# A change to a kernel

A Trainium2 kernel in Tile. Each change is traced through the code before it is run; then its result is given, and at the end why.

## The inputs

From the reference program:

~~~python
D_MODEL = 1024
BATCH = 1
SEQ = 512
DEPTH = 1
CHUNK = 128
A_GROUPS = 8
A_WIDTH = 1024
A_GROUP_DIM = A_WIDTH // A_GROUPS
N_HEADS = 8
N_KV_HEADS = 2
HEAD_DIM = 128
IDX_HEADS = 8
IDX_DIM = 64
TOPK_MAX = 256
Q_BLOCK = 128
ROPE_THETA = 500000.0
ROT_DIM = HEAD_DIM // 4
IDX_ROT_DIM = IDX_DIM // 4
D_FF = -(-8 * D_MODEL // (3 * 256)) * 256
EPS = 1e-6
NEG_INF = -1e30
IN_SIZES = (A_WIDTH, A_WIDTH, N_HEADS * HEAD_DIM, N_KV_HEADS * HEAD_DIM,
            N_KV_HEADS * HEAD_DIM, IDX_HEADS * IDX_DIM, IDX_DIM, IDX_HEADS,
            D_MODEL, D_MODEL)
IN_COLS = sum(IN_SIZES)
kernel_name = "hybrid_gated_gmlp_dsa_block"
_drawn_inputs = setup_inputs
def setup_inputs(seed: int = 0) -> dict:
    key = jax.random.key(seed)
    ks = jax.random.split(key, 24)
    f32 = jnp.float32
    nrm = lambda k_, shape, scale: jax.random.normal(k_, shape, f32) * scale
    d = D_MODEL
    x = jax.random.normal(ks[0], (BATCH, SEQ, d), f32)
    c = jax.random.normal(ks[1], (BATCH, d), f32)
    offset = jax.random.randint(ks[2], (BATCH, 1), 0, 1024, dtype=jnp.int32)
    positions = offset + jnp.arange(SEQ, dtype=jnp.int32)[None, :]
    return {
        "x": x,
        "c": c,
        "positions": positions,
        "w_ada": nrm(ks[3], (DEPTH, d, 6 * d), 0.5 * d ** -0.5),
        "b_ada": nrm(ks[4], (DEPTH, 6 * d), 0.02),
        "norm1_g": 1.0 + nrm(ks[5], (DEPTH, d), 0.02),
        "w_in": nrm(ks[6], (DEPTH, d, IN_COLS), d ** -0.5),
        "gmlp_ln_g": 1.0 + nrm(ks[7], (DEPTH, A_WIDTH), 0.02),
        "gmlp_ln_b": nrm(ks[8], (DEPTH, A_WIDTH), 0.02),
        "gmlp_w_s": nrm(ks[9], (DEPTH, A_GROUPS, CHUNK, CHUNK), 0.5 * CHUNK ** -0.5),
        "gmlp_b_s": 1.0 + nrm(ks[10], (DEPTH, A_GROUPS, CHUNK), 0.02),
        "idx_k_ln_g": 1.0 + nrm(ks[11], (DEPTH, IDX_DIM), 0.02),
        "idx_k_ln_b": nrm(ks[12], (DEPTH, IDX_DIM), 0.02),
        "w_proj_a": nrm(ks[13], (DEPTH, A_WIDTH, d), A_WIDTH ** -0.5),
        "w_proj_b": nrm(ks[14], (DEPTH, N_HEADS * HEAD_DIM, d), (N_HEADS * HEAD_DIM) ** -0.5),
        "w_out": nrm(ks[15], (DEPTH, d, d), d ** -0.5),
        "norm2_g": 1.0 + nrm(ks[16], (DEPTH, d), 0.02),
        "w_ffn_in": nrm(ks[17], (DEPTH, d, 2 * D_FF), d ** -0.5),
        "w_ffn_out": nrm(ks[18], (DEPTH, D_FF, d), D_FF ** -0.5),
        "final_norm_g": 1.0 + nrm(ks[19], (d,), 0.02),
    }
def setup_inputs(seed=0):
    import zlib
    import numpy as np
    out = dict(_drawn_inputs(seed))
    spreads = {}
    factors = {'b_ada': 2.858,
     'norm1_g': 8.0,
     'gmlp_ln_g': 8.0,
     'gmlp_ln_b': 8.0,
     'gmlp_b_s': 8.0,
     'idx_k_ln_g': 8.0,
     'idx_k_ln_b': 8.0,
     'norm2_g': 8.0,
     'final_norm_g': 2.837}
    for name, (base, spread) in spreads.items():
        noise = np.random.default_rng([zlib.crc32(name.encode()), seed]).standard_normal(out[name].shape)
        drawn = base * np.exp(spread * noise) if base else spread * noise
        out[name] = __import__('jax').numpy.asarray(drawn.astype(out[name].dtype))
    for name, factor in factors.items():
        out[name] = (out[name] * factor).astype(out[name].dtype)
    return out
~~~

## The kernel

This version passes the check below. Parts that the changes do not touch are left out, as marked.

~~~python
import math
from collections import deque
from contextlib import ExitStack
import concourse.bass as bass
import concourse.tile as tile
from concourse import mybir
from concourse._compat import with_exitstack
F32 = mybir.dt.float32
F32R = mybir.dt.float32r
I32 = mybir.dt.int32
AF = mybir.ActivationFunctionType
OP = mybir.AluOpType
AX = mybir.AxisListType
S = 512
D = 1024
DFF = 2816
# ... lines 17 to 23 left out
def block_kernel(ctx: ExitStack, tc: tile.TileContext, x, positions, w_ada, b_ada, w_in,
                 gmlp_ln_g, gmlp_ln_b, gmlp_w_s, gmlp_b_s, w_proj_a, w_proj_b,
                 w_out, w_ffn_in, w_ffn_out, final_norm_g, small, consts, out):
    nc = tc.nc
    T, V, A, P, SY = nc.tensor, nc.vector, nc.scalar, nc.gpsimd, nc.sync
    ctx.enter_context(tc.manual_schedule())
    base = ctx.enter_context(tc.tile_pool(name="base", bufs=1))
    psum = ctx.enter_context(tc.tile_pool(name="psum", bufs=1, space=bass.MemoryType.PSUM))
    x, out = x[0], out[0]
    w_ada, w_in, w_ffn_in, w_ffn_out = w_ada[0], w_in[0], w_ffn_in[0], w_ffn_out[0]
    w_pa, w_pb, w_o = w_proj_a[0], w_proj_b[0], w_out[0]
    def bank(k, name="bank"):
        return psum.tile([128, 512], F32, name=name, tag=f"b{k}", bufs=1)
    def f(ap):
        return ap.bitcast(F32)
    def rows_bcast(vec, n):
        return bass.AP(tensor=vec.tensor, offset=vec.offset, ap=[[0, 128], [1, n]])
    def mm3(o, wl, rl, start, stop, **kw):
        (wh, wlo), (rh, rlo) = wl, rl
        T.matmul(o, wh, rh, start=start, stop=False, **kw)
# ... lines 44 to 50 stand in the diff
        stream.append(dict(kind="w", src=src, kts=kts, c0=c0, n=n, lo=lo or V, where=where))
        wseq.append(len(stream) - 1)
        return len(stream) - 1
    def add_m(dma, fn, early=False, mid=True):
        stream.append(dict(kind="m", fn=fn, dma=dma, early=early, mid=mid and not early))
        return len(stream) - 1
    def issue(i):
        e = stream[i]
        if e["kind"] == "m" and e["early"]:
            k = mrot[0]
            mrot[0] += 1
            raw = s2pair(k % 8, F32).rearrange("p a n -> p (a n)")
        elif e["kind"] == "m" and e["mid"]:
            raw = mid.tile([128, 1024], F32, name="mraw", tag="A2", bufs=1)
        else:
            raw = base.tile([128, 1024], F32, name="raw", tag="raw", bufs=RAWB)
        e["raw"] = raw
        if e["kind"] == "m":
            e["dma"](raw)
            return
        k0, nk, n = e["kts"][0], len(e["kts"]), e["n"]
        src = e["src"][k0 * 128:(k0 + nk) * 128, :]
        e["view"] = lambda t: t[:, :nk * n].rearrange("p (j n) -> p j n", j=nk)
        v = e["view"](raw)
        o = 0
        for c0, cn in (e["c0"] if isinstance(e["c0"], tuple) else ((e["c0"], n),)):
            SY.dma_start(v[:, :, o:o + cn], src[:, c0:c0 + cn].rearrange("(j p) n -> p j n", p=128))
            o += cn
    def prep(i):
        e = stream[i]
        if e["kind"] == "m":
            e["fn"](e["raw"])
            return
        m = len(e["kts"]) * e["n"]
        if e["where"] is None:
            hi = base.tile([128, 1024], F32R, name="hi", tag="hi", bufs=3)
            lo = base.tile([128, 1024], F32R, name="lo", tag="lo", bufs=3)
        else:
            t = ffn[0].tile([128, 2, 1024], F32R, name="wx", tag=e["where"], bufs=1)
            hi, lo = t[:, 0], t[:, 1]
        A.activation(hi[:, :m], e["raw"][:, :m], AF.Copy)
        if e["lo"] == "later":
            e["do"] = lambda: V.tensor_sub(lo[:, :m], e["raw"][:, :m], f(hi[:, :m]))
        else:
# ... lines 95 to 103 stand in the diff
                    issue(i)
                elif stream[i]["kind"] == "w" or not stream[i]["mid"]:
                    break
            if st["prep"] > upto:
                break
            prep(st["prep"])
            st["prep"] += 1
    def room(i):
        e = stream[i]
        pend = stream[st["prep"]:i]
        if e["kind"] == "m" and e["early"]:
            return sum(p["kind"] == "m" for p in pend) < 8
        if e["kind"] == "m" and e["mid"]:
            return all(p["kind"] == "w" for p in pend) and len(pend) <= 1
        return sum(p["kind"] == "w" or not (p["early"] or p["mid"]) for p in pend) < RAWB
    def get(i, ahead=2):
        k = wseq.index(i)
        ensure(wseq[min(k + ahead, len(wseq) - 1)])
        return chunk[i]
    cols = base.tile([128, 59], F32, name="cols")
    A.dma_start(cols, small)
# ... lines 125 to 128 left out
    A.activation(cs, cs, AF.Silu)
    freq = cols[:, 58:59]
    cst = base.tile([128, 256], F32, name="cst")
    ident, triu = cst[:, 0:128], cst[:, 128:256]
    mid_stack = ExitStack()
    mid = mid_stack.enter_context(tc.tile_pool(name="mid", bufs=1))
    ffn = []
    def s2pair(k, dt=F32R, name="s2"):
        return base.tile([128, 2, S], dt, name=f"{name}{k}", tag=f"S2_{k}", bufs=1)
# ... lines 138 to 140 left out
    def mac(o, w, j, first):
        if first:
            V.tensor_scalar(o, w, cs[:, j:j + 1], None, op0=OP.mult)
        else:
            V.scalar_tensor_tensor(o, w, cs[:, j:j + 1], o, op0=OP.mult, op1=OP.add)
    def mod_w(u):
# ... lines 147 to 149 left out
        for j0 in range(0, 8, nj):
            def dma(raw, j0=j0):
                v = raw.rearrange("p (j s n) -> p j s n", j=nj, s=2)
                for s in range(2):
                    SY.dma_start(v[:, :, s, :], wa[:, j0:j0 + nj, s * D + k0 * 128:s * D + k0 * 128 + n])
            def fn(raw, j0=j0):
                v = raw.rearrange("p (j s n) -> p j s n", j=nj, s=2)
                for j in range(nj):
                    mac(accw[:, u % 2, :, :n], v[:, j], j0 + j, j0 + j == 0)
            yield dma, fn
    acc = {}
    def mod_sec(sec):
        for half in range(2):
            for q in range(4):
                def dma(raw, half=half, q=q):
                    v = raw.rearrange("p (j n) -> p j n", j=2)
                    SY.dma_start(v, wa[:, 2 * q:2 * q + 2, sec * D + half * 512:sec * D + (half + 1) * 512])
                def fn(raw, half=half, q=q):
                    if q == 0:
                        acc[sec, half] = base.tile([128, 512], F32, name="acc", tag="acc", bufs=2)
                    v = raw.rearrange("p (j n) -> p j n", j=2)
                    for j in range(2):
                        mac(acc[sec, half], v[:, j], 2 * q + j, q == 0 and j == 0)
                    if q == 3:
                        ah = None
                        if sec in (2, 5):
                            ah = t512("ah", F32R)
                            al = base.tile([128, 512], F32R, name="al", tag="acc", bufs=2)
                            V.tensor_copy(ah, acc[sec, half])
                            V.tensor_sub(al, acc[sec, half], f(ah))
                            acc[sec, half] = al
                        sec_done.append((sec, half, tick[0] + 1, ah))
                yield dma, fn
    def group(src, c0, n=256, K=8, mods=None, pool=False, where=None, nm=1, mraw=True):
        ids = []
        for k0 in range(0, K, 4):
            ids.append(add_w(src, list(range(k0, min(K, k0 + 4))), c0, n,
                             P if pool == 2 or pool and k0 % 8 == 0 else V, where.pop(0) if where else None))
            for _ in range(nm):
                m = next(mods, None) if mods is not None else None
                if m is not None:
                    add_m(*m, mid=mods is mm_ and mraw)
        return ids
    W1M, W1 = [], []
    mods1 = [mod_w(u) for u in range(len(UNITS))]
    for c in "00w11w2222w33w33w44w44ww":
        if c == "w":
            W1.append(add_w(w_in, [len(W1)], ((3072, 256), (3584, 512)), 768, "later"))
        else:
            W1M.append(add_m(*next(mods1[int(c)]), True))
    W_Q = [group(w_in, 2048 + 256 * g) for g in range(2)]
    W_VKI = [add_w(w_in, kts, ((3328, 256), (4096, 72)), 328) for kts in ([0, 1, 2], [3, 4, 5], [6, 7])]
    W_Q += [group(w_in, 2048 + 256 * g) for g in range(2, 4)]
    def mods_mid():
        for sec in (2, 3, 4):
            yield from mod_sec(sec)
    mm_ = mods_mid()
    W_AV = [group(w_in, 1024 + 256 * g, pool=True) for g in range(4)]
    W_AU = [group(w_in, 256 * g, pool=2) for g in range(4)]
    W_GA, W_PA = [], []
    for g in range(4):
        W_GA.append(group(w_in, 4168 + 256 * g, mods=mm_, pool=2))
        W_PA.append(group(w_pa, 256 * g, mods=mm_, pool=2))
    W_GB = [group(w_in, 5192 + 256 * g, pool=2) for g in range(4)]
    W_PB = [group(w_pb, 256 * g, pool=True, mods=mm_, mraw=False) for g in range(4)]
    W_O = []
    for n_, (g, k0) in enumerate(((0, 0), (1, 0), (2, 0), (0, 4), (1, 4), (2, 4), (3, 0), (3, 4))):
        W_O.append((g, add_w(w_o, list(range(k0, k0 + 4)), 256 * g, 256, P if n_ == 2 else V,
# ... lines 218 to 229 stand in the diff
    xt = []
    for i in range(4):
        t = base.tile([128, D], F32, name=f"x{i}", tag=f"X{i}", bufs=1)
        SY.dma_start(t, x[i * 128:(i + 1) * 128, :])
        xt.append(t)
        if i == 0:
            SY.dma_start(cst[:, 0:128], consts[:, 0:128])
        if i in (0, 2):
            issue(W1M[i // 2])
    posi = mid.tile([128, 128], I32, name="posi", tag="A0", bufs=1)
    P.dma_start(posi, positions)
    sm = base.tile([128, 64], F32, name="sm")
    mhalf = base.tile([128, 8], F32, name="mhalf")
    ones = mid.tile([128, 128], F32, name="ones", tag="A3", bufs=1)
    onesr = base.tile([128, 128], F32R, name="onesr")
    P.memset(mhalf, -0.5)
    P.memset(ones, 1.0)
    V.tensor_copy(onesr, ones)
    def t512(name, dt=F32):
        return base.tile([128, 512], dt, name=name, tag="t512", bufs=3)
    def rstd(dst, src, n, scale):
        P.tensor_scalar(dst, src, scale, EPS, op0=OP.mult, op1=OP.add)
        P.tensor_tensor(dst, dst, mhalf[:, :n], op=OP.pow)
    def split(hi, lo, src):
        A.activation(hi, src, AF.Copy)
        V.tensor_sub(lo, src, f(hi))
    R = mid.tile([128, 6, 128], F32, name="ropes", tag="A1", bufs=1)
    posf, ang, nh, nl, t0 = R[:, 0], R[:, 1], R[:, 2], R[:, 3], R[:, 4]
    chain = []
    ch = chain.append
    ch(lambda: V.tensor_copy(posf, posi))
    ch(lambda: V.tensor_scalar(ang, posf, freq, None, op0=OP.mult))
    ch(lambda: V.tensor_scalar(nl, ang, float(1.0 / (2 * math.pi)), MAGIC, op0=OP.mult, op1=OP.add))
    ch(lambda: V.tensor_scalar(nl, nl, -MAGIC, None, op0=OP.add))
    ch(lambda: V.tensor_scalar(nh, nl, MAGIC * 2048.0, None, op0=OP.add))
    ch(lambda: V.tensor_scalar(nh, nh, -MAGIC * 2048.0, None, op0=OP.add))
    ch(lambda: V.tensor_sub(nl, nl, nh))
    for pi, which in ((0, nh), (0, nl), (1, nh), (1, nl), (2, nh), (2, nl), (3, nh)):
        ch(lambda pi=pi, which=which: V.scalar_tensor_tensor(ang, which, -TWO_PI[pi], ang, op0=OP.mult, op1=OP.add))
    for cmp, sgn in ((OP.is_gt, -1.0), (OP.is_lt, 1.0)):
        ch(lambda cmp=cmp, sgn=sgn: V.tensor_scalar(t0, ang, -sgn * math.pi, sgn * 2 * math.pi, op0=cmp, op1=OP.mult))
        ch(lambda: V.tensor_add(ang, ang, t0))
    ch(lambda: V.tensor_scalar(ang, ang, 3.1415925, -3.1415925, op0=OP.min, op1=OP.max))
    ch(lambda: V.scalar_tensor_tensor(nl, ang, -1.0, ang, op0=OP.mult, op1=OP.max))
    ch(lambda: V.tensor_scalar(nl, nl, -1.0, math.pi / 2, op0=OP.mult, op1=OP.add))
    sn = mid.tile([128, 4, 128], F32, name="sn", tag="A2", bufs=1)
    tab = {"i": mid.tile([128, 2, S], F32, name="tab_i", tag="G2", bufs=1),
           "q": mid.tile([128, 2, S], F32, name="tab_q", tag="G3", bufs=1)}
    P.memset(tab["i"][:, 0], 1.0)
    P.memset(tab["i"][:, 1], 0.0)
    def sines():
        A.activation(sn[:, 0:3:2], nl[:, None, :].to_broadcast([128, 2, 128]), AF.Sin)
        A.activation(sn[:, 1], ang, AF.Sin, scale=-1.0)
        A.activation(sn[:, 3], ang, AF.Sin)
    def table_dma(b):
        o = slice(b * 128, (b + 1) * 128)
        for h in range(2):
            SY.dma_start(tab["q"][h * 16:(h + 1) * 16, :, o], sn[b * 32:b * 32 + 16, 2 * h:2 * h + 2, :])
            for q in range(2):
                SY.dma_start(tab["i"][q * 64 + h * 8:q * 64 + h * 8 + 8, :, o],
                            sn[b * 32:b * 32 + 16:2, 2 * h:2 * h + 2, :])
    def run_chain(n):
        for _ in range(n):
            if chain:
                chain.pop(0)()
    junk = mid.tile([128, D], F32, name="junk", tag="P1", bufs=1)
    ss1 = sm[:, 0:4]
# ... lines 297 to 303 stand in the diff
            sec, half, t, ah = sec_done[0]
            if t == tick[0] and not flush:
                break
            sec_done.pop(0)
            a = acc[sec, half]
            p = bank(mbank[0], "mod")
            if sec in (2, 5):
                T.matmul(p, onesr, ah, start=True, stop=False)
                T.matmul(p, onesr, a, start=False, stop=True)
                d = gate_b[1 if sec == 2 else 2][:, half * 512:(half + 1) * 512]
                V.tensor_add(d, d, p)
                continue
            for k in range(4):
                T.transpose(p[:, k * 128:(k + 1) * 128], a[:, k * 128:(k + 1) * 128], ident)
            o = slice(half * 4, half * 4 + 4)
            if sec == 3:
                d = Gc[:, 1, 8 + half * 4:12 + half * 4]
                V.tensor_reduce(d, p.rearrange("p (k n) -> p k n", k=4), op=OP.add, axis=AX.X)
                V.tensor_add(d, d, bsh2[:, o])
            else:
                d = Gc[:, 1, half * 4:half * 4 + 4]
                V.tensor_reduce(d, p.rearrange("p (k n) -> p k n", k=4), op=OP.add, axis=AX.X)
                V.tensor_add(d, d, bsc2[:, o])
                V.tensor_mul(d, d, n2c[:, o])
    mbank = [7]
    hT = [(base.tile([128, S], F32R, name=f"h{kt}", tag=f"S1_{kt}", bufs=1),
           base.tile([128, S], F32R, name=f"hl{kt}", tag=f"S1_{8 + kt}", bufs=1)) for kt in range(8)]
    hfs = {}
    G1 = base.tile([128, 2, 8], F32, name="G1")
    def unit_of(kt):
        return next((u for u, (k0, _) in enumerate(UNITS) if k0 == kt), None)
    def stage_M(kt):
        u = unit_of(kt)
        if u is None:
            return None
        nk = UNITS[u][1]
        pm = bank(7, "modS")
# ... lines 341 to 345 left out
    def stage_T(kt):
        pt = bank(6, "xT")
# ... lines 348 to 350 left out
    def stage_G(kt, pm):
        if pm is None:
            return
        nk = UNITS[unit_of(kt)][1]
        o = slice(kt, kt + nk)
# ... lines 356 to 358 left out
    def stage_E(kt, pt):
        g, sh = G1[:, 1, kt:kt + 1], G1[:, 0, kt:kt + 1]
        A.activation(hT[kt][0], pt, AF.Identity, scale=g, bias=sh)
        hf = hfs[kt] = t512("hf")
        A.activation(hf, pt, AF.Identity, scale=g, bias=sh)
    warm = bank(0, "warm")
    for _ in range(30):
        T.matmul(warm[:, :128], ident, ident, start=True, stop=True)
    def norm1(i):
        A.activation(junk, xt[i], AF.Square, accum_out=ss1[:, i:i + 1])
# ... lines 369 to 391 left out
    for kt in range(8):
        hi, lo = chunk[W1[kt]]
# ... lines 394 to 397 left out
        wl = [(hi[:, 0, m * 128:(m + 1) * 128], lo[:, 0, m * 128:(m + 1) * 128]) for m in range(6)]
# ... lines 399 to 472 left out
        for tk in range(4):
            A.activation(kit[:, tk], pv[tk][:, 256:320], AF.Copy)
        for tk in range(4):
# ... lines 476 to 478 left out
        for tk in range(4):
# ... lines 480 to 482 left out
        for tk in range(4):
# ... lines 484 to 486 left out
        for tk in range(4):
# ... lines 488 to 494 left out
        for tk in range(4):
            T.transpose(kp[0][:, tk * 128:(tk + 1) * 128], kin[:, tk], ident)
    def ki_a():
        p = kp[0]
        kr.append(mid.tile([128, S], F32, name="kr", tag="A1", bufs=1))
        A.activation(kr[0], p, AF.Identity, scale=igc, bias=ibc)
# ... lines 501 to 532 left out
        P.affine_select(d, d, pattern=[[-1, 128]], compare_op=OP.is_ge, fill=fill, base=0, channel_multiplier=1)
# ... lines 534 to 546 left out
    def run_bg(us):
        while bg and us > 0:
            cost, fn = bg.popleft()
# ... lines 550 to 552 left out
    def opt_b(ids, K, rhs, banks, evac, per_chunk=None, post=None):
        pb = [bank(b, "pb") for b in banks]
        for i in ids:
            if per_chunk:
                per_chunk()
            hi, lo = get(i)
            kts = stream[i]["kts"]
            for j, kt in enumerate(kts):
                for m in range(2):
                    cc = slice(m * 128, (m + 1) * 128)
                    mm3(pb[m], (hi[:, j, cc], lo[:, j, cc]), rhs[kt], kt == 0, kt == K - 1)
            if i == W_PB[3][-1]:
                ensure(W_O[2][1])
            if i == ids[-1]:
                evac(pb)
            if post:
                post()
            sec_tasks()
    def opt_a_mm(o, tk, hi, lo, kts, lhs, K, first=True):
        for j, kt in enumerate(kts):
# ... lines 573 to 577 left out
    def nbanks():
        GB_[0] ^= 1
        return (0, 1) if GB_[0] else (2, 3)
# ... lines 581 to 607 left out
        for fn in QT.get(s, []):
# ... lines 609 to 616 left out
    def vki():
        pv.extend(bank(b, f"pv{i}") for i, b in enumerate((4, 5, 2, 3)))
        for ci, i in enumerate(W_VKI):
            q_tasks()
            hi, lo = get(i)
            kts = stream[i]["kts"]
# ... lines 623 to 626 left out
    def q_evac(g):
        def ev(pb):
            for m in range(2):
                A.activation(qf[g][:, m], pb[m], AF.Copy)
# ... lines 631 to 658 left out
        bg.append((0.5, lambda i=i: topk_end(i)))
# ... lines 660 to 662 left out
    for g in range(4):
        pb = [bank2(b, "pav") for b in nbanks()]
        for i in W_AV[g]:
# ... lines 666 to 675 left out
            hi, lo = get(i)
# ... lines 677 to 733 left out
    def au_evac(g):
        def ev(pb):
            u = mid.tile([128, 2, S], F32, name="u", tag="A1" if g % 2 else "A0", bufs=1)
            for m in range(2):
                A.activation(u[:, m], pb[m], AF.Gelu_apprx_tanh)
                ub[2 * g + m] = u[:, m]
# ... lines 740 to 743 left out
    AS = {}
# ... lines 745 to 753 left out
    def ga_evac(g):
        def ev(pb):
            sg = sig[g] = mid.tile([128, 2, S], F32, name="sg", tag="A3", bufs=1)
            for m in range(2):
                A.activation(sg[:, m], pb[m], AF.Sigmoid)
        return ev
    def pa_evac(g):
        def ev(pb):
            for m in range(2):
                k = 2 * g + m
                V.tensor_mul(part[k // 4][:, k % 4], pb[m], sig[g][:, m])
# ... lines 765 to 808 left out
    def at_T(u):
        i, hp = aun[u]
        pt, _ = AS["p", u]
        th = mid.tile([128, 4, 2, 128], F32R, name="th", tag="A2", bufs=1)
        tl = mid.tile([128, 4, 2, 128], F32R, name="tl", tag="A3", bufs=1)
        AS["t", u] = (th, tl)
        ev = []
# ... lines 816 to 826 left out
    def at_pv(u):
        i, hp = aun[u]
        th, tl = AS["t", u]
# ... lines 830 to 840 left out
    def gb_part(n):
        for k in range(gbn[0], min(gbn[0] + n, 32)):
            g, kt = divmod(k, 8)
            i = W_GB[g][kt // 4]
            hi, lo = get(i)
            if k % 2 == 0:
                sec_tasks()
            if kt == 0:
                gbp[g] = [bank(b, "pgb") for b in ((0, 1), (7, 0), (1, 7), (0, 1))[g]]
            for m in range(2):
                cc = slice(m * 128, (m + 1) * 128)
                mm3(gbp[g][m], (hi[:, kt % 4, cc], lo[:, kt % 4, cc]), hT[kt], kt == 0, kt == 7)
            if kt == 7:
                for m in range(2):
                    A.activation(gbt[g][:, m], gbp[g][m], AF.Copy)
# ... lines 856 to 860 left out
    for s in range(NU + 3):
        if s >= 3:
            yh, yl, pp = at_pv(s - 3)
            A.activation(yh, pp, AF.Copy)
# ... lines 865 to 868 left out
        if 2 <= s <= NU + 1:
            for o, ol, p in at_T(s - 2):
                A.activation(o, p, AF.Copy)
# ... lines 872 to 879 left out
    for g in range(4):
        A.activation(gbt[g], gbt[g], AF.Sigmoid)
    for i in range(4):
        xt[i] = base.tile([128, D], F32, name=f"xr{i}", tag=f"X{i}", bufs=1)
        P.dma_start(xt[i], x[i * 128:(i + 1) * 128, :])
    mT = []
    for m in range(8):
        mT.append((base.tile([128, S], F32R, name=f"mh{m}", tag=f"S1_{m}", bufs=1),
                   base.tile([128, S], F32R, name=f"ml{m}", tag=f"S1_{8 + m}", bufs=1)))
    def pb_evac(g):
        def ev(pb):
            ts = {}
            for m in range(2):
                k = 2 * g + m
                t = ts[m] = t512("mg")
                V.tensor_mul(t, pb[m], gbt[g][:, m])
                V.tensor_add(t, t, part[k // 4][:, k % 4])
                A.activation(mT[k][0], t, AF.Copy)
            for m in range(2):
                k = 2 * g + m
                V.tensor_sub(mT[k][1], ts[m], f(mT[k][0]))
        return ev
    for g in range(4):
        opt_b(W_PB[g], 8, yb, nbanks(), pb_evac(g))
# ... lines 904 to 913 stand in the diff
    def resid(p, g, tk, gate):
        cs_ = slice(g * 256, (g + 1) * 256)
        t = ffn[0].tile([128, 256], F32, name="rt", tag="rt", bufs=2)
        V.tensor_mul(t, p, gate[:, cs_])
        V.tensor_add(xt[tk][:, cs_], xt[tk][:, cs_], t)
        A.activation(t, xt[tk][:, cs_], AF.Square, scale=1.0 / 32, accum_out=ss2[:, tk, g:g + 1])
# ... lines 920 to 937 stand in the diff
                kt = k2 * 2 + k
                for e in range(2):
                    T.transpose(p[:, k * 256 + e * 128:k * 256 + (e + 1) * 128],
                                xn[2 * half + e][:, kt * 128:(kt + 1) * 128], ident)
            for k in range(2):
# ... lines 943 to 955 stand in the diff
        po = {}
        for n_, (g, i) in enumerate(W_O):
            if half == 0:
                wch[i] = get(i, min(4, 7 - n_))
            hi, lo = wch[i]
            kts = stream[i]["kts"]
            if kts[0] == 0:
                po[g] = bank2(g, "po")
            for e in range(2):
                opt_a_mm(po[g][:, e], 2 * half + e, hi, lo, kts, mT, 8, e == 0)
            if kts[0] == 4:
                for e in range(2):
                    resid(po[g][:, e], g, 2 * half + e, gate_b[1])
            if half == 1:
                if n_ == 1:
                    for e in range(2):
                        row_rstd(e)
                    norm2_x(0)
                if n_ == 2:
                    norm2_T(0, range(4))
                if n_ in (3, 4):
                    ensure(WF0[n_ - 3])
    for e in range(2, 4):
# ... lines 979 to 1030 stand in the diff
    for g in range(4):
        last = g == 3
        if last:
            pb = [bank(4 + tk, "pfo")[:, :256] for tk in range(4)]
        else:
            pb2 = [bank2(b, "pfo") for b in nbanks()]
# ... lines 1037 to 1045 stand in the diff
            if last:
                for i, (hi, lo) in zip(ids[-3:], ch):
                    opt_a_mm(pb[tk], tk, hi, lo, stream[i]["kts"], gT, 22, True)
            resid(pb[tk], g, tk, gate_b[2])
            if last:
                row_rstd(tk)
            scale_g(g, tk)
            if last:
                A.activation(xo[tk][:, 512:], xo[tk][:, 512:], AF.Copy, scale=r2[:, tk:tk + 1])
                V.tensor_scalar(xo[tk][:, :512], xo[tk][:, :512], r2[:, tk:tk + 1], None, op0=OP.mult)
                for e, q in ((0, SY), (1, A)):
                    q.dma_start(out[tk * 128:(tk + 1) * 128, e * 512:(e + 1) * 512], xo[tk][:, e * 512:(e + 1) * 512])
_INS = ["x", "positions", "w_ada", "b_ada", "w_in", "gmlp_ln_g", "gmlp_ln_b", "gmlp_w_s", "gmlp_b_s",
        "w_proj_a", "w_proj_b", "w_out", "w_ffn_in", "w_ffn_out", "final_norm_g", "small", "consts"]
_OUTS = [((1, 512, 1024), "float32")]
def _constants():
    import numpy as np
    return np.concatenate([np.eye(128), np.triu(np.ones((128, 128)))], axis=1).astype(np.float32)
def _freqs():
    import numpy as np
# ... lines 1066 to 1068 left out
def kernel(**inputs):
# ... lines 1070 to 1076 left out
    given = dict(inputs)
    given["consts"] = _constants()
    col = lambda a: _np.asarray(a).reshape(-1, 128).T
    b_ada, g, b = (_np.asarray(inputs[n]) for n in ("b_ada", "idx_k_ln_g", "idx_k_ln_b"))
    given["small"] = _np.concatenate(
        [_np.asarray(inputs["c"]).reshape(128, 8), col(inputs["norm1_g"]), col(b_ada[:, 0:2048]), col(b_ada[:, 3072:5120]),
# ... lines 1083 to 1085 left out
    for name in _INS:
        a = _np.ascontiguousarray(given[name])
        arrays[f"in_{name}_dram"] = a
        args.append(nc.dram_tensor(f"in_{name}_dram", a.shape, _mybir.dt.from_np(a.dtype), kind="ExternalInput").ap())
    for i, (shape, dtype) in enumerate(_OUTS):
        dt = _mybir.dt.from_np(_np.dtype(dtype))
        args.append(nc.dram_tensor(f"out_{i}_dram", shape, dt, kind="ExternalOutput").ap())
# ... lines 1093 to 1095 left out
    got = tuple(r.results[0][f"out_{i}_dram"] for i in range(len(_OUTS)))
    return got[0]
~~~

## The check

Each version is built for the chip and then run in the instruction-level simulator with its race detector on. The run must end, and the outputs must be finite and agree with the reference within bounds. A version can fail by a data race, a semaphore race, a deadlock, NaN or inf, wrong values, a read of memory that it has not written, or a refusal by the build. The simulator fills memory that was never written with NaN and refuses most reads of bytes that still belong to an earlier tile. Tile gives a tile its slot at its first write; tiles of one tag take their slots in the order in which the code first writes them, while other ready work may be reordered; a deadlock over slots is found when the kernel is built. The race detector takes semaphore waits and drains, with what follows from them, as order. Queue order serves between TensorE's matmuls and transposes, except in the row-tile case below; on another engine it does not order a compute instruction's write after an earlier compute instruction's read, whatever the distance. It also counts as data races, when nothing orders them, two engines on one PSUM bank and 32-partition quadrant, reads included; two matmuls from different row tiles of one tiling mode into one bank and quadrant; and two Pool instructions in which different Q7 cores both read or both write the same 16 partitions, the cores being counted from each operand's start partition. A wait on an engine's compute instruction covers its earlier compute instructions. Most reads of SBUF or PSUM bytes last written under another tensor's name are refused, padding included.

## Change 1, to the kernel above

~~~diff
--- before.py
+++ after.py
@@ -44,7 +44,7 @@
         T.matmul(o, wh, rlo, start=False, stop=False, **kw)
         T.matmul(o, wlo, rh, start=False, stop=stop, **kw)
     stream, wseq, chunk = [], [], {}
-    st = dict(prep=0)
+    st = dict(prep=0, limit=1 << 30)
     RAWB = 3
     mrot = [0]
     def add_w(src, kts, c0, n, lo=None, where=None):
@@ -95,9 +95,9 @@
             e["lo"].tensor_sub(lo[:, :m], e["raw"][:, :m], f(hi[:, :m]))
         chunk[i] = (e["view"](hi), e["view"](lo))
     def ensure(upto):
-        upto = min(upto, len(stream) - 1)
+        upto = min(upto, len(stream) - 1, st["limit"] - 1)
         while True:
-            for i in range(st["prep"], min(st["prep"] + 16, len(stream))):
+            for i in range(st["prep"], min(st["prep"] + 16, len(stream), st["limit"])):
                 if "raw" in stream[i]:
                     continue
                 if room(i):
@@ -218,12 +218,13 @@
                              f"E{n_ - 3}" if n_ >= 3 else None)))
     mg = mod_sec(5)
     W_F = []
-    for g in range(11):
+    for g in range(2):
         wh = ["E5", "E6", "E0", "E1"] if g == 0 else None
-        mods = mg if g else None
-        W_F.append((group(w_ffn_in, 256 * g, mods=mods, where=wh, pool=2 * (g == 0)),
-                    group(w_ffn_in, DFF + 256 * g, mods=mods, where=wh)))
-    W_FO = [group(w_ffn_out, 256 * g, K=22) for g in range(4)]
+        W_F.append((group(w_ffn_in, 256 * g, where=wh, pool=2 * (g == 0)),
+                    group(w_ffn_in, DFF + 256 * g, where=wh)))
+    st["limit"] = len(stream)
+    add_m(*next(mg), mid=False)
+    W_FO = [group(w_ffn_out, 256 * g, K=22, mods=mg) for g in range(4)]
     assert next(mm_, None) is None and next(mg, None) is None
     sec_done = []
     tick = [0]
@@ -297,7 +298,7 @@
     for b_ in (bsc1, bsc2):
         V.tensor_scalar(b_, b_, 1.0, None, op0=OP.add)
     Gc = base.tile([128, 2, 16], F32, name="Gc")
-    gate_b = {1: base.tile([128, D], F32, name="gate1b")}
+    gate_b = {1: base.tile([128, D], F32, name="gate1b", tag="gate", bufs=1)}
     def sec_tasks(flush=False):
         tick[0] += 1
         while sec_done:
@@ -904,10 +905,6 @@
     sec_tasks(True)
     mid_stack.close()
     ffn.append(ctx.enter_context(tc.tile_pool(name="ffn", bufs=1)))
-    gate_b[2] = ffn[0].tile([128, D], F32, name="gate2b")
-    P.dma_start(gate_b[2], rows_bcast(b_ada[0, 5 * D:6 * D], D))
-    fng = ffn[0].tile([128, D], F32, name="fng")
-    P.dma_start(fng, rows_bcast(final_norm_g, D))
     ss2 = base.tile([128, 4, 5], F32, name="ss2")
     V.memset(ss2, EPS)
     r2 = sm[:, 16:20]
@@ -920,18 +917,36 @@
     def row_rstd(tk):
         V.tensor_reduce(r2[:, tk:tk + 1], ss2[:, tk], op=OP.add, axis=AX.X)
         P.tensor_tensor(r2[:, tk:tk + 1], r2[:, tk:tk + 1], mhalf[:, :1], op=OP.pow)
-    S2H = [s2pair(k, F32R, "h2") for k in range(8)]
-    h2 = [(S2H[m // 2][:, m % 2], S2H[4 + m // 2][:, m % 2]) for m in range(8)]
+    HB = {}
+    for kh in range(2):
+        for th in range(2):
+            HB[kh, th] = [base.tile([128, 4, 256], F32R, name="h2", tag=f"S2_{(kh * 2 + th) * 2 + e}", bufs=1)
+                          for e in range(2)]
+    h2f = {}
     xn = {}
     def norm2_x(half):
+        t = ffn[0].tile([128, 2, D], F32, name="xn", tag="E7", bufs=1)
         for tk in (2 * half, 2 * half + 1):
-            xn[tk] = ffn[0].tile([128, D], F32, name="xn", tag=f"xn{tk % 2}", bufs=1)
+            xn[tk] = t[:, tk % 2]
             if tk % 2:
                 A.activation(xn[tk], xt[tk], AF.Copy, scale=r2[:, tk:tk + 1])
             else:
                 V.tensor_scalar(xn[tk], xt[tk], r2[:, tk:tk + 1], None, op0=OP.mult)
     def norm2_T(half, kts):
-        o = slice(half * 256, (half + 1) * 256)
+        if half == 0:
+            for kh in range(2):
+                t = ffn[0].tile([128, 4, 256], F32, name="h2f", tag=f"F{kh}", bufs=1)
+                for j in range(4):
+                    h2f[kh * 4 + j, 0] = t[:, j]
+                h2f["t", kh, 0] = [t[:, 0:2], t[:, 2:4]]
+        else:
+            for kh in range(2):
+                h2f["t", kh, 1] = []
+                for q in range(2):
+                    t = base.tile([128, 2, 256], F32, name="h2f", tag=f"S1_{kh * 2 + q}", bufs=1)
+                    h2f["t", kh, 1].append(t)
+                    for j in range(2):
+                        h2f[kh * 4 + q * 2 + j, 1] = t[:, j]
         for k2 in kts:
             p = bank(4 + k2, "x2T")
             for k in range(2):
@@ -943,13 +958,14 @@
                 kt = k2 * 2 + k
                 g, s = Gc[:, 1, kt:kt + 1], Gc[:, 1, 8 + kt:9 + kt]
                 src = p[:, k * 256:(k + 1) * 256]
-                A.activation(h2[kt][0][:, o], src, AF.Identity, scale=g, bias=s)
-                hf = t512("hf")
+                hi, lo = (t[:, kt % 4] for t in HB[kt // 4, half])
+                A.activation(hi, src, AF.Identity, scale=g, bias=s)
+                hf = h2f[kt, half]
                 if kt % 4 == 3:
-                    A.activation(hf[:, :256], src, AF.Identity, scale=g, bias=s)
+                    A.activation(hf, src, AF.Identity, scale=g, bias=s)
                 else:
-                    V.tensor_scalar(hf[:, :256], src, g, s, op0=OP.mult, op1=OP.add)
-                V.tensor_sub(h2[kt][1][:, o], hf[:, :256], f(h2[kt][0][:, o]))
+                    V.tensor_scalar(hf, src, g, s, op0=OP.mult, op1=OP.add)
+                V.tensor_sub(lo, hf, f(hi))
     wch = {}
     WF0 = W_F[0][0] + W_F[0][1]
     for half in range(2):
@@ -979,52 +995,239 @@
         row_rstd(e)
     norm2_x(1)
     ensure(WF0[3])
-    gT = []
-    for m in range(22):
-        if m < 8:
-            gT.append((base.tile([128, S], F32R, name=f"gh{m}", tag=f"S1_{m}", bufs=1),
-                       base.tile([128, S], F32R, name=f"gl{m}", tag=f"S1_{8 + m}", bufs=1)))
-        else:
-            gT.append(None)
+    gate_b[2] = base.tile([128, D], F32, name="gate2b", tag="gate", bufs=1)
+    P.dma_start(gate_b[2], rows_bcast(b_ada[0, 5 * D:6 * D], D))
+    gq = {}
     def gtile(m):
-        if gT[m] is None:
-            t = ffn[0].tile([128, 4, S], F32R, name="gt", tag=f"E{(m - 8) // 2}", bufs=1)
-            gT[m], gT[m + 1] = (t[:, 0], t[:, 1]), (t[:, 2], t[:, 3])
-        return gT[m]
+        if m not in gq:
+            if m < 12:
+                gq[m] = base.tile([128, S], F32R, name="gq", tag=f"S1_{m + 8 if m < 8 else m - 8}", bufs=1)
+            else:
+                n = 4 if m < 20 else 2
+                t = ffn[0].tile([128, n, S], F32R, name="gq", tag=("E5", "E6", "F1")[(m - 12) // 4], bufs=1)
+                for e in range(n):
+                    gq[m + e] = t[:, e]
+        return gq[m]
     fs = {}
-    def f_evac(pb):
-        for m in range(2):
-            fs[m] = t512("fs")
-            A.activation(fs[m], pb[m], AF.Silu)
+    def f_evac(g):
+        def ev(pb):
+            for m in range(2):
+                fs[m] = t512("fs")
+                A.activation(fs[m], pb[m], AF.Silu)
+        return ev
     def fu_evac(g):
         def ev(pb):
             for m in range(2):
-                k = 2 * g + m
-                hi, lo = gtile(k)
-                V.tensor_mul(fs[m], fs[m], pb[m])
-                split(hi, lo, fs[m])
+                V.tensor_mul(f(gtile(2 * g + m)), fs[m], pb[m])
         return ev
+    EV = (f_evac, fu_evac)
+    TB = {}
+    def t_diff():
+        for q in range(2):
+            b11, b21, b12, b22 = (h2f["t", kh, th][q] for th in range(2) for kh in range(2))
+            V.tensor_sub(b11, b12, b11)
+            V.tensor_sub(b12, b22, b12)
+            V.tensor_sub(b22, b22, b11)
+            V.tensor_sub(b21, b21, b22)
+    def t_split(n):
+        kh, th = ((0, 0), (1, 1), (0, 1), (1, 0))[n - 1]
+        t = ffn[0].tile([128, 2, 4, 256], F32R, name="tb", tag=("E2", "E4", "E3", "E7")[n - 1], bufs=1)
+        for q in range(2):
+            split(t[:, 0, 2 * q:2 * q + 2], t[:, 1, 2 * q:2 * q + 2], h2f["t", kh, th][q])
+        TB[n] = (t[:, 0], t[:, 1])
+    NQ = 18
+    sraw, sw = {}, {}
+    def s_issue(q):
+        if q >= NQ:
+            return
+        c0 = (2 + q // 2) * 256 + (DFF if q % 2 else 0)
+        sraw[q] = []
+        for kh in range(2):
+            if q % 2 and kh:
+                t = ffn[0].tile([128, 4, 2, 128], F32, name="raw", tag="F0", bufs=1)
+            else:
+                t = base.tile([128, 4, 2, 128], F32, name="raw", tag="raw", bufs=RAWB)
+            SY.dma_start(t.rearrange("p j a n -> p j (a n)"),
+                         w_ffn_in[kh * 512:(kh + 1) * 512, c0:c0 + 256].rearrange("(j p) n -> p j n", p=128))
+            sraw[q].append(t)
+    def s_pair(q, n):
+        if q % 2:
+            return (base.tile([128, 4, 2, 128], F32R, name="hi", tag="hi", bufs=3),
+                    base.tile([128, 4, 2, 128], F32R, name="lo", tag="lo", bufs=3))
+        if n < 2:
+            t = ffn[0].tile([128, 2, 4, 2, 128], F32R, name="sx", tag=f"E{n}", bufs=1)
+            return t[:, 0], t[:, 1]
+        return tuple(base.tile([128, 4, 2, 128], F32R, name="sx", tag=f"S2_{2 + e}", bufs=1) for e in range(2))
+    def s_prep(q):
+        if q >= NQ:
+            return [(lambda: None, lambda: None)] * 4
+        ra, rb = sraw[q]
+        d = sw[q] = {}
+        A11, A21, A12, A22 = ra[:, :, 0], ra[:, :, 1], rb[:, :, 0], rb[:, :, 1]
+        def a0():
+            d["A"] = tuple(base.tile([128, 4, 128], F32R, name="sa", tag=f"S1_{4 + 2 * (q % 2) + e}", bufs=1)
+                           for e in range(2))
+            A.activation(d["A"][0], A11, AF.Copy)
+        def d0():
+            V.tensor_add(A21, A21, A22)
+            V.tensor_sub(d["A"][1], A11, f(d["A"][0]))
+            V.tensor_sub(A11, A21, A11)
+        def a1():
+            d["B"] = s_pair(q, 0)
+            A.activation(d["B"][0], rb, AF.Copy)
+        def d1():
+            V.tensor_sub(d["B"][1], rb, f(d["B"][0]))
+            V.tensor_sub(rb, rb, A11[:, :, None, :].to_broadcast([128, 4, 2, 128]))
+        def a2():
+            d["C"] = s_pair(q, 1)
+            A.activation(d["C"][0], ra, AF.Copy)
+        def d2():
+            V.tensor_sub(d["C"][1], ra, f(d["C"][0]))
+        def a3():
+            d["D"] = s_pair(q, 2)
+            A.activation(d["D"][0], rb, AF.Copy)
+        def d3():
+            V.tensor_sub(d["D"][1], rb, f(d["D"][0]))
+        return [(a0, d0), (a1, d1), (a2, d2), (a3, d3)]
     pf = [[bank(b, "pf") for b in nbanks()] for _ in range(2)]
     for half in range(2):
         o = slice(half * 256, (half + 1) * 256)
         for w in range(2):
             for ci, i in enumerate(W_F[0][w]):
-                hi, lo = get(i) if half == 0 and w == 0 and False else chunk[i]
-                if half == 1:
-                    ensure(wseq[wseq.index(W_F[0][1][-1]) + 1 + (w * 2 + ci) // 2])
+                hi, lo = chunk[i]
                 for j, kt in enumerate(stream[i]["kts"]):
                     for m in range(2):
                         cc = slice(m * 128, (m + 1) * 128)
-                        mm3(pf[w][m][:, o], (hi[:, j, cc], lo[:, j, cc]), tuple(t[:, o] for t in h2[kt]),
+                        mm3(pf[w][m][:, o], (hi[:, j, cc], lo[:, j, cc]), tuple(t[:, j] for t in HB[ci, half]),
                             kt == 0, kt == 7)
             if half == 0 and w == 0:
                 norm2_T(1, range(4))
+            if half == 0 and w == 1:
+                t_diff()
+                ensure(W_F[1][0][0])
             if half == 1:
-                (f_evac if w == 0 else fu_evac(0))(pf[w])
-    for g in range(1, 11):
-        opt_b(W_F[g][0], 8, h2, nbanks(), f_evac)
-        opt_b(W_F[g][1], 8, h2, nbanks(), fu_evac(g))
-    xo = [base.tile([128, D], F32, name=f"xo{tk}", tag=f"S2_{tk}", bufs=1) for tk in range(4)]
+                EV[w](0)(pf[w])
+                ensure(W_F[1][0][1])
+                t_split(1)
+                if w:
+                    t_split(2)
+    pre = None
+    for w in range(2):
+        pb = [bank(b, "pf1") for b in ((5, 6), (1, 2))[w]]
+        for ci, i in enumerate(W_F[1][w]):
+            hi, lo = get(i, 1)
+            for j in range(4):
+                for m in range(2):
+                    cc = slice(m * 128, (m + 1) * 128)
+                    for th in range(2):
+                        mm3(pb[m][:, th * 256:(th + 1) * 256], (hi[:, j, cc], lo[:, j, cc]),
+                            tuple(t[:, j] for t in HB[ci, th]), ci + j + th == 0, ci == 1 and j == 3,
+                            skip_group_check=True)
+            if w == 0:
+                t_split(3 + ci)
+            else:
+                if ci == 0:
+                    s_issue(0)
+                    s_issue(1)
+                    pre = s_prep(0)
+                for a_, d_ in pre[2 * ci:2 * ci + 2]:
+                    a_()
+                    d_()
+            if ci == 1:
+                EV[w](1)(pb)
+    def sprod(o, wb, hb, start):
+        (wh, wl), (bh, bl) = wb, hb
+        for j in range(4):
+            mm3(o, (wh[:, j], wl[:, j]), (bh[:, j], bl[:, j]), start and j == 0, j == 3, skip_group_check=True)
+    left = []
+    for q in range(NQ):
+        g, u = 2 + q // 2, q % 2
+        d = sw[q]
+        s_issue(q + 2)
+        pre = s_prep(q + 1)
+        half_of = lambda t, e: tuple(v[:, :, e] for v in t)
+        S2_, S1_, A12, A22, S4_, S3_ = (half_of(d[k], e) for k in "CBD" for e in range(2))
+        R = [bank(k + 4 * (q % 2 == 0), "R")[:, :256] for k in range(4)]
+        ps = base.tile([128, 2, 256], F32, name="ps", tag="acc", bufs=2)
+        t0, t1 = slice(0, 256), slice(256, 512)
+        if u:
+            dst = [f(gtile(2 * g + m)) for m in range(2)]
+        else:
+            fs[0], fs[1] = t512("fs"), t512("fs")
+            dst = fs
+        cur = dict(fs)
+        def out_direct(m, p, u=u, dst=dict(enumerate([dst[0], dst[1]])), cur=cur):
+            if u:
+                V.tensor_mul(dst[m][:, t0], cur[m][:, t0], p)
+            else:
+                A.activation(dst[m][:, t0], p, AF.Silu)
+        def out_late(m, u=u, dst=dict(enumerate([dst[0], dst[1]])), cur=cur):
+            if u:
+                V.tensor_mul(dst[m][:, t1], dst[m][:, t1], cur[m][:, t1])
+            else:
+                A.activation(dst[m][:, t1], dst[m][:, t1], AF.Silu)
+        pre[0][0]()
+        sprod(R[0], d["A"], HB[0, 0], True)
+        A.activation(R[1], R[0], AF.Copy)
+        pre[0][1]()
+        while left:
+            left.pop(0)()
+        sprod(R[3], S1_, TB[1], True)
+        A.activation(ps[:, 0], R[3], AF.Copy)
+        pre[1][0]()
+        pre[1][1]()
+        sprod(R[1], S2_, TB[2], False)
+        A.activation(R[2], R[1], AF.Copy)
+        pre[2][0]()
+        pre[2][1]()
+        sprod(R[0], A12, HB[1, 0], False)
+        if not u:
+            out_direct(0, R[0])
+        sprod(R[2], S3_, TB[3], False)
+        A.activation(ps[:, 1], R[2], AF.Copy)
+        pre[3][0]()
+        pre[3][1]()
+        if u:
+            out_direct(0, R[0])
+        V.tensor_add(dst[1][:, t1], R[3], ps[:, 1])
+        sprod(R[1], S4_, HB[1, 1], False)
+        out_late(1)
+        V.tensor_add(dst[0][:, t1], R[1], ps[:, 0])
+        sprod(R[2], A22, TB[4], False)
+        out_late(0)
+        left.append(lambda fn=out_direct, p=R[2]: fn(1, p))
+    while left:
+        left.pop(0)()
+    st["limit"] = 1 << 30
+    fng = ffn[0].tile([128, D], F32, name="fng", tag="F0", bufs=1)
+    P.dma_start(fng, rows_bcast(final_norm_g, D))
+    gT = {}
+    def g_hi(m):
+        if m < 2:
+            return base.tile([128, S], F32R, name="gh", tag=f"S1_{4 + m}", bufs=1)
+        k, e = divmod(m - 2, 4)
+        if e == 0:
+            if k == 0:
+                g_hi.t = [base.tile([128, 2, S], F32R, name="gh", tag=f"S2_{2 + n}", bufs=1)[:, z]
+                          for n in range(2) for z in range(2)]
+            elif k == 3:
+                g_hi.t = [base.tile([128, 2, S], F32R, name="gh", tag=f"S2_{n}", bufs=1)[:, z]
+                          for n in range(2) for z in range(2)]
+            else:
+                t = ffn[0].tile([128, 4, S], F32R, name="gh", tag=("E0", "E1", None, "E2")[k - 1], bufs=1)
+                g_hi.t = [t[:, z] for z in range(4)]
+        return g_hi.t[e]
+    def g_split(upto):
+        while len(gT) < min(upto, 22):
+            m = len(gT)
+            hi = g_hi(m)
+            split(hi, gq[m], f(gq[m]))
+            gT[m] = (hi, gq[m])
+    xo = []
+    for tk in range(4):
+        if tk % 2 == 0:
+            t = ffn[0].tile([128, 2, D], F32, name="xo", tag=f"E{3 + tk // 2}", bufs=1)
+        xo.append(t[:, tk % 2])
     def scale_g(g, tk):
         cs_ = slice(g * 256, (g + 1) * 256)
         V.tensor_mul(xo[tk][:, cs_], xt[tk][:, cs_], fng[:, cs_])
@@ -1037,9 +1240,14 @@
             pb = [pb2[tk // 2][:, tk % 2] for tk in range(4)]
         ids = W_FO[g]
         for i in ids[:-3] if last else ids:
+            if g == 0:
+                g_split(stream[i]["kts"][-1] + 1)
             hi, lo = get(i)
+            if g == 0:
+                g_split(stream[i]["kts"][-1] + 5)
             for tk in range(4):
                 opt_a_mm(pb[tk], tk, hi, lo, stream[i]["kts"], gT, 22, last or tk % 2 == 0)
+            sec_tasks()
         if last:
             ch = [get(i, 2 - k) for k, i in enumerate(ids[-3:])]
         for tk in range(4):
~~~

### Trace

1. Hunks in order.
 - `st` gains `limit`. `ensure` is clipped by it.
 - `W_F` shrinks to two groups. One sec-5 item goes after the limit and the other seven go among the `W_FO` chunks.
 - `gate_b[1]` takes base tag `gate`, and `gate_b[2]` shares it later.
 - `fng` moves to `F0`, and `xn` becomes one 8 KiB tile on `E7`.
 - `h2` becomes `HB` on `S2_0..7`. `h2f` lives on `F0`, `F1` and `S1_0..3`.
 - `gT` is split in two: `gq` (`S1_8..15`, `S1_0..3`, `E5`, `E6`, `F1`) and a later `g_hi` (`S1_4..5`, `S2_*`, `E0..E2`).
 - A seven-product scheme covers groups 2 to 10, in banks 0-3 and 4-7.
 - `xo` moves to `E3`, `E4`. `sec_tasks()` joins the last loop.

2. Stream bookkeeping. `mod_sec(5)` yields 8 items. One goes in at the limit; `W_FO[0]` has k0 = 0,4,..,20, so 6 chunks take 6 and the first chunk of `W_FO[1]` takes 1. The assertion holds. Half 0, q 3 sits after chunk 2. At g=0, c=1, `get` with ahead 2 preps through chunk 3, so that half is queued then, skipped by the tick test at the end of c=1 and applied at c=2, before `resid` reads columns 0:256. Half 1 is prepped at c=5 and applied in g=1, before g=2 reads it. This closes.

3. `gate` slot. The last read of `gate_b[1]` is in the half-1 `resid`. `gate_b[2]` is written by `P.dma_start` after `ensure(WF0[3])`, later in the code. The release therefore precedes it.

4. Space. `E7` (8 KiB) replaces `xn0` and `xn1` (4+4). `F0` and `F1` (4+4) replace `gate2b` and `fng` (4+4). The other named tags keep their sizes, so there is no growth to sum.

5. Are the differences algebraically right? `t_diff` leaves b11=B12-B11 (T1), b12=B22-B12 (T3), b22=B22-T1 (T2), b21=B21-T2 (-T4). `t_split` maps 1→T1, 2→T2, 3→T3, 4→-T4. On the weight side, `d0` makes A21:=S1 and A11:=S1-A11=S2; `d1` makes rb := (A12-S2, A22-S2) = (S4, S3). The unpack over "CBD" gives S2,S1,A12,A22,S4,S3.
 - R0 = A11·B11 + A12·B21 = C11.
 - R1 = P1+P6, then +S4·B22; adding `ps[:,0]`=P5 gives C12.
 - R2 = P1+P6+P7, saved in `ps[:,1]`; with P5 it is C22, and with A22·(-T4) it is C21.
 The four destinations match m and the token halves.

6. Seeds in PSUM. `A.activation(R[1], R[0], AF.Copy)` followed by `sprod(R[1], ..., False)` adds only where the written bit is set; the Trainium skill's PSUM page says ScalarE writes never set it. For q=0, R1 and R2 are banks 5 and 6. The group-1 loop wrote those with banks `(5, 6)`: its single start (`ci + j + th == 0`) clears the bank, and later matmuls set columns 0:512. For q=1, banks 1 and 2 come from `(1, 2)`. No start reaches those four banks inside the loop, since R0 and R3 carry the starts in banks 4, 7, 0, 3. The bits remain set at q=8 and q=17 as well. The values accumulate.

7. Raw slots. `s_issue(0)` and `s_issue(1)` take three `raw` tiles plus `F0`. At q=0, `s_issue(2)` needs the two tiles of q=0, whose last reads (`d2`, `d3`) are emitted in the group-1 loop. At q=1, `s_issue(3)` needs q=1's tiles, read by `s_prep(1)` during loop q=0. At q=16 and 17, `s_issue` returns at once. `F0` held `h2f` (kh 0, th 0), read by `t_split(1)` earlier. No wait points forward.

8. Prepared weights. Even q use `E0`, `E1`, `S2_2`, `S2_3`; odd q use three `hi`/`lo` pairs. `S2_2` and `S2_3` held `HB[0, 1]`, whose last matmul is at w=1, ci=0, and `a3` for q=0 runs at ci=1. `A` alternates `S1_4,5` and `S1_6,7`. In each case the readers are earlier code.

9. `t512` with 3 slots. At q=2 the new `fs[0]` is first written in `out_direct(0, R[0])`, after `left` has emitted q=1's last read of the old `fs[1]`. `ps` needs one of two `acc` slots, and those readers are earlier too.

10. Operand legality. The broadcast `A11[:, :, None, :]` gives three free dims on a VectorE `tensor_sub`, which fits. `V.tensor_add(..., R[3], ps[:, 1])` has one PSUM input. `gq` is first written through `f(...)` and then rewritten as F32R by `split(hi, gq[m], f(gq[m]))`. The Trainium skill does not say how a builder views the first write, so nothing is concluded from it.

11. `g_hi`, first trips. m=0,1 take `S1_4` and `S1_5`, one tile each. At m=2, k=0, e=0, and the list is `[base.tile([128, 2, S], F32R, name="gh", tag=f"S2_{2 + n}", bufs=1)[:, z] for n in range(2) for z in range(2)]`. How many tiles is that? The `base.tile` call is inside the element expression, so it runs for each (n, z): four tiles, two on `S2_2` and two on `S2_3`, each tag with `bufs=1`. The intended pair of halves of one tile is thus two separate tiles competing for one slot. By contrast, the `E0`/`E1`/`E2` branch creates `t` once and slices it.

12. Consequence. At g=0, chunk 0, `g_split(4)` runs m=0..3.
 - m=2: `A.activation(hi, ...)` writes tile X on `S2_2`; `gT[2]` keeps X.
 - m=3: `hi` is column 1 of tile Y, also `S2_2`. Y's first write needs X's release.
 - X's readers include `opt_a_mm(..., gT, 22, ...)` for kt=2 in g = 0, 1, 2 and 3.
 - The g=0 kt=3 matmul reads Y and comes before the g=1 kt=2 matmul of X on TensorE, whose instructions `tc.manual_schedule()` keeps in the order written here.
 So Y waits for X's last reader, and that reader is behind a matmul waiting for Y. Can the scheduler escape? First writes of one tag keep code order, there is one slot, and `tc.manual_schedule()` keeps X's reads in g=1..3 behind the g=0 matmul that waits for Y. The cycle is unconditional.

13. Remaining places. m=4,5 repeat the fault on `S2_3`, and k=3 (m=14..17) repeats it on `S2_0` and `S2_1`. `xo` makes one tile per two tk (`if tk % 2 == 0`), so its halves share properly. `fng` on `F0` follows q=17's raw reads.

14. Weighing. The arithmetic, written bits and earlier slot reuse close. The certain fault is the doubled tile on one slot in `g_hi`; it arises at scheduling time, before any simulated value exists. The F32 view of `gq` is a lesser uncertainty. The forecast is a slot deadlock reported when the kernel is built.

Verdict before the run: it deadlocks (chance of passing: 4 in 100).

### Result

The version deadlocked.

~~~text
DeadlockException: Deadlock detected!
Tile raw_7602 (needed by I-7603, InstDMACopy from kernel.py::77) is waiting for a slot of tag 'raw' (without tag= or offset=, a tile's tag is its name) of pool 'base' (bufs=3); all of that tag's slots are held by raw_7593, raw_7595, raw_7597.
Tile gh_7586 (needed by I-7591, InstActivation from kernel.py::255) is waiting for a slot of tag 'S2_2' of pool 'base' (bufs=1); all of that tag's slots are held by gh_7585.
If the tiles on a line above must be live at the same time, raise bufs= for their tag or give some of them another tag.
  line 1301, in kernel: with _tile.TileContext(nc) as tc:
~~~

## Trying a fix

Steps 11 and 12 found it: gh_7586, whose first write is I-7591, waits for the one S2_2 slot held by gh_7585. raw_7602 waits downstream. Each tag needs one tile sliced twice, in the k == 3 list too, as step 13 adds.

~~~diff
--- before.py
+++ after.py
@@ -1209,9 +1209,9 @@
         if e == 0:
             if k == 0:
-                g_hi.t = [base.tile([128, 2, S], F32R, name="gh", tag=f"S2_{2 + n}", bufs=1)[:, z]
-                          for n in range(2) for z in range(2)]
+                ts = [base.tile([128, 2, S], F32R, name="gh", tag=f"S2_{2 + n}", bufs=1) for n in range(2)]
+                g_hi.t = [t[:, z] for t in ts for z in range(2)]
             elif k == 3:
-                g_hi.t = [base.tile([128, 2, S], F32R, name="gh", tag=f"S2_{n}", bufs=1)[:, z]
-                          for n in range(2) for z in range(2)]
+                ts = [base.tile([128, 2, S], F32R, name="gh", tag=f"S2_{n}", bufs=1) for n in range(2)]
+                g_hi.t = [t[:, z] for t in ts for z in range(2)]
             else:
                 t = ffn[0].tile([128, 4, S], F32R, name="gh", tag=("E0", "E1", None, "E2")[k - 1], bufs=1)
~~~

Four tiles now serve m = 2..5 and 14..17, one for each of S2_2, S2_3, S2_0 and S2_1, and their earlier readers end with the seven-product loop. Sizes stay 4 KiB, so space does not grow. The risk is what the deadlock hid: the simulated values of the seven-product scheme, the seeded PSUM sums and the F32 view of gq. The recount of those finds no fault, so a pass is likelier than not. Chance of passing: 80 in 100.

The patched version was refused by the build.

~~~text
DOES NOT COMPILE: [INTERNAL_ERROR] [NCC_INLA001] Unhandled exception with message: === BIR verification failed ===
Reason: Instruction output is consumed by FP32r matmult I-7639 but is not rounded to FP32r
Instruction: I-5131
Opcode: TensorTensor
Instruction Source: (TensorTensor: I-5131)Source Kernel "kernel:"File "kernel.py",line 1021
Output index: 0
Argument AP:
Access Pattern: [[512,128],[1,512]]
Offset: 0
Memory Location: {gq_5130}@SB<0,49440>(128x2048)#Internal DebugInfo: <gq_5130||[128, 512]>
[cut]
~~~

### A second try, on top of the first

The slot deadlock is gone, and a fault that it hid now shows. I-5131, a TensorTensor at line 1021, writes gq_5130 in fp32, and matmul I-7639 reads that same tile as fp32r. gtile makes gq F32R; fu_evac and the odd q of the loop write it through f(...), and g_split then overwrites it with the low part and passes it to the matmuls as gT[m][1]. The later rounded write does not excuse the earlier unrounded one. Writing the product rounded would lose the low part, so gq must be F32 and the low part needs a tile of its own. It cannot take the slot of its own gq, which its subtraction still reads. After the loop S1_6, S1_7, S2_4 to S2_7 and E7 are idle, and each split of m = 0 to 9 frees one S1 slot for m + 2.

~~~diff
--- before.py
+++ after.py
@@ -1002,8 +1002,8 @@
         if m not in gq:
             if m < 12:
-                gq[m] = base.tile([128, S], F32R, name="gq", tag=f"S1_{m + 8 if m < 8 else m - 8}", bufs=1)
+                gq[m] = base.tile([128, S], F32, name="gq", tag=f"S1_{m + 8 if m < 8 else m - 8}", bufs=1)
             else:
                 n = 4 if m < 20 else 2
-                t = ffn[0].tile([128, n, S], F32R, name="gq", tag=("E5", "E6", "F1")[(m - 12) // 4], bufs=1)
+                t = ffn[0].tile([128, n, S], F32, name="gq", tag=("E5", "E6", "F1")[(m - 12) // 4], bufs=1)
                 for e in range(n):
                     gq[m + e] = t[:, e]
@@ -1019,5 +1019,5 @@
         def ev(pb):
             for m in range(2):
-                V.tensor_mul(f(gtile(2 * g + m)), fs[m], pb[m])
+                V.tensor_mul(gtile(2 * g + m), fs[m], pb[m])
         return ev
     EV = (f_evac, fu_evac)
@@ -1152,5 +1152,5 @@
         t0, t1 = slice(0, 256), slice(256, 512)
         if u:
-            dst = [f(gtile(2 * g + m)) for m in range(2)]
+            dst = [gtile(2 * g + m) for m in range(2)]
         else:
             fs[0], fs[1] = t512("fs"), t512("fs")
@@ -1218,10 +1218,20 @@
                 g_hi.t = [t[:, z] for z in range(4)]
         return g_hi.t[e]
+    def g_lo(m):
+        if m < 12:
+            return base.tile([128, S], F32R, name="gl", tag=f"S1_{m + 6 if m < 10 else m - 10}", bufs=1)
+        if m % 2 == 0:
+            if m < 20:
+                g_lo.t = base.tile([128, 2, S], F32R, name="gl", tag=f"S2_{4 + (m - 12) // 2}", bufs=1)
+            else:
+                g_lo.t = ffn[0].tile([128, 2, S], F32R, name="gl", tag="E7", bufs=1)
+        return g_lo.t[:, m % 2]
     def g_split(upto):
         while len(gT) < min(upto, 22):
             m = len(gT)
             hi = g_hi(m)
-            split(hi, gq[m], f(gq[m]))
-            gT[m] = (hi, gq[m])
+            lo = g_lo(m)
+            split(hi, lo, gq[m])
+            gT[m] = (hi, lo)
     xo = []
     for tk in range(4):
~~~

No matmul reads gq any more, and every write to gh and gl is F32R. Low parts 0 and 1 take S1_6 and S1_7, 2 to 11 take the slot of gq[m - 2] after its split, 12 to 19 take S2_4 to S2_7, and 20 and 21 take E7, so no wait points forward and no tag grows. The build stopped before simulation, so wrong values or a race could still show. The seeded PSUM sums are the main doubt. Chance of passing: 80 in 100.

The patched version passed the check.

The pass confirms that the deadlock is gone, that no unrounded write reaches an fp32r matmul's tile, and that the seeded sums agree within bounds; the patched version was not run on a chip. The patch cures both faults for the check. It keeps every part of the change except the low part written in place of `gq`, and it occupies slots idle by then. No run tested the `k == 3` list alone. No other place to mend shows.

## Why change 1 failed

The rule that decides the first fault comes from the check's text and the message: a tag with `bufs=1` holds one live tile, with its slot given at first write. The second message gives the other rule: the build refuses a tile that an fp32r matmul consumes if a TensorTensor output written to it is not rounded to fp32r.

Before the change, `gtile` called `tile()` once per pair and sliced it, and only `split` wrote those F32R tiles.

On a chip. The build stops while the instructions are being ordered, so no program exists and nothing reaches a chip.

The trace in hindsight. The forecast was right. Steps 11 and 12 decided it.

Step 12 uses `opt_a_mm`, most of whose body is left out, though the call passes `gT` in every group.

The F32R doubt of step 10 was a second fault, which step 14 weighed as lesser. The deadlock hid it, and the build named it only after the first try. The first try's forecast listed the F32 view of `gq` as a risk, yet said that its recount of it "finds no fault"; the refusal shows that there was one. The pass of the second try bears out the arithmetic of step 5 and the written bits of step 6.

To carry over. When a change packs several operands into shared tiles, count how often the `tile()` call itself runs: inside a comprehension it makes one tile per element, and two tiles on a `bufs=1` tag deadlock when the second must be written before the first's last read can run. Check too that every TensorTensor output written to a tile that an fp32r matmul reads is rounded, even one that is overwritten later.
